# A change to a kernel

A Trainium2 kernel in raw Bass. Each change is traced through the code before it is run; then its result is given, and at the end why.

## The inputs

From the reference program:

~~~python
D_MODEL = 1024
BATCH = 1
SEQ = 128
DEPTH = 2
DEC_BATCH = 1
DEC_SEQ = 512
PAST_LEN = 128
GRID_W = 64
CONV_W = 256
CONV_K = 31
NA_HEADS = 4
NA_HEAD_DIM = 64
NA_W = NA_HEADS * NA_HEAD_DIM
NA_ROWS_MAX = 8
NA_COLS = 16
NA_QB = 16
NA_KB = NA_QB + NA_COLS
NA_CTX_QB = 128
DN_HEADS = 4
DN_DK = 128
DN_DV = 128
DN_QK_W = DN_HEADS * DN_DK
DN_V_W = DN_HEADS * DN_DV
DN_CONV_K = 5
DN_CHUNK = 64
ROPE_BASE = 10000.0
MIX_W = CONV_W + NA_W + DN_V_W
OFF_CONV = 0
OFF_NA = OFF_CONV + 2 * CONV_W
OFF_DN_QKV = OFF_NA + 3 * NA_W
OFF_DN_Z = OFF_DN_QKV + 2 * DN_QK_W + DN_V_W
OFF_DN_AB = OFF_DN_Z + DN_V_W
PROJ_W = OFF_DN_AB + 4 * DN_HEADS
N_GROUPS = 4
EXPERTS_PER_GROUP = 4
N_EXPERTS = N_GROUPS * EXPERTS_PER_GROUP
TOP_K = 2
D_EXPERT = 256
EPS = 1e-6
NEG_INF = -1e30
kernel_name = "hybrid_conv_natten_deltanet_hmoe_prefix_step"
~~~

The reference program's inputs, by name, type and shape:

~~~text
x_prompt: float32 [1, 128, 1024]
x_sample: float32 [1, 512, 1024]
cache_na_k: float32 [1, 2, 128, 4, 64]
cache_na_v: float32 [1, 2, 128, 4, 64]
state_delta: float32 [1, 2, 2, 4, 128, 128]
c: float32 [1, 1024]
c_ctx: float32 [1024]
w_mod: float32 [2, 1024, 6144]
b_mod: float32 [2, 6144]
g_norm1: float32 [2, 1024]
g_norm2: float32 [2, 1024]
w_in: float32 [2, 1024, 3344]
conv_a_w: float32 [2, 31, 256]
conv_a_b: float32 [2, 256]
ln_a_g: float32 [2, 256]
ln_a_b: float32 [2, 256]
na_rel_bias: float32 [2, 4, 15, 31]
dn_conv_w: float32 [2, 5, 1536]
dn_a_log: float32 [2, 2, 4]
dn_dt_bias: float32 [2, 2, 4]
dn_norm_g: float32 [2, 128]
w_out: float32 [2, 1024, 1024]
router_wg: float32 [2, 1024, 4]
router_bg: float32 [2, 4]
router_we: float32 [2, 1024, 16]
router_be: float32 [2, 16]
w1: float32 [2, 16, 1024, 256]
w3: float32 [2, 16, 1024, 256]
w2: float32 [2, 16, 256, 1024]
g_final: float32 [1024]
~~~

## The kernel

This version passes the check below. Parts that the changes do not touch are left out, as marked.

~~~python
from contextlib import ExitStack
import numpy as np
import concourse.bass as bass
from concourse import mybir
from concourse.alu_op_type import AluOpType as ALU
ACT = mybir.ActivationFunctionType
F32 = mybir.dt.float32
AX = mybir.AxisListType.X
P = 128
L = 2
D = 1024
KD = D // P
TS, TC = 512, 128
T = TS + TC
# ... lines 15 to 22 left out
NE, NG, EPG, FE = 16, 4, 4, 256
# ... lines 24 to 27 left out
CLEN = TS + CPAD + TC
DLEN = TS + DPAD + TC
DST = DLEN + 2
CU, SLEN = CLEN + 2 * CPAD, DLEN + 2 * DPAD
RO, CO = 15, 31
# ... lines 33 to 40 stand in the diff
R_LNG, R_LNB, R_DW, R_NG, R_GF = 128, 130, 132, 192, 193
NROW2 = 201 - 128
G_GLU, G_DN, G_Z, G_QK = 0, 4, 16, 20
G_ATT, G_CTX, G_OUT, G_MOE = 24, 40, 42, 50
G_ALL = G_MOE + KD
NPAIR = ((2 * T + NE * (P - 1)) // P + 1) // 2
NBLK = 2 * NPAIR
C_ID, C_PERM, C_ONE = 0, 128, 256
# ... lines 49 to 53 left out
C_IOTA = C_NEG + GRID
C_SC = C_IOTA + 4
# ... lines 56 to 62 stand in the diff
    c[:, C_ID:C_ID + P] = np.eye(P)
    c[i, C_PERM + (i ^ 32)] = 1.0
    c[:, C_ONE:C_ONE + P] = 1.0
    pos = np.arange(TS)
# ... lines 67 to 84 left out
    c[:, C_IOTA:C_IOTA + 4] = np.arange(4)
    c[:, C_SC] = EPS
    c[:, C_SC + 1] = -0.5 * np.log(DK)
    c[:, C_SC + 2] = 1.0
    c[:, C_THR:C_THR + NCH] = P * np.arange(NCH)
# ... lines 90 to 95 stand in the diff
        self.sem, self.per_layer, self.first = sem, per_layer, first
    def at(self, layer, n):
        return layer * self.per_layer + (n + self.first)
def build(nc, x_prompt, x_sample, cache_k, cache_v, state, c, c_ctx, w_mod, b_mod, g1, g2, w_in, conv_w,
          conv_b, ln_g, ln_b, rel_bias, dn_conv_w, a_log, dt_bias, norm_g, w_out, wg, bg, we, be, w1, w3, w2,
# ... lines 101 to 106 left out
    with ExitStack() as ctx:
        def sb(name, shape):
            return ctx.enter_context(nc.sbuf_tensor(name, shape, F32))
        def signal(name, per_layer, first=0):
            return Signal(ctx.enter_context(nc.semaphore(name)), per_layer, first)
        def heads(ap):
            return ap.rearrange("p (h n) -> p h n", h=4)
        ps = ctx.enter_context(nc.psum_tensor("ps", [P, 8 * 512], F32))
        ring = [sb(f"ring{i}", [P, SLOT]) for i in range(3)]
# ... lines 116 to 119 left out
        tok = sb("tok", [P, 2, NCH, DH * DK])
        zs = sb("zs", [P, DH, T])
        mixA = sb("mixA", [P, 2, CLEN])
        mixb_reg = sb("mixb_reg", [P, 2 * SLEN])
        mixB = mixb_reg[:, 0:2 * T].rearrange("p (t n) -> p t n", t=2)
# ... lines 125 to 131 stand in the diff
        prm = tmp_reg[:, 0:2 * P].rearrange("p (t n) -> p t n", t=2)
        cin_reg = sb("cin_reg", [P, 2 * CU])
        cin = cin_reg[:, :].rearrange("p (t n) -> p t n", t=2)
# ... lines 135 to 148 stand in the diff
        rbias = carve(20)
        wr = carve(KD * 20).rearrange("p (k n) -> p k n", k=KD)
        wab = carve(KD * 16).rearrange("p (k n) -> p k n", k=KD)
        st = carve(16)
        rt = small[:, at[0]:at[0] + 400]
# ... lines 154 to 163 left out
        def bank(b, n=512):
            return ps[:, 512 * b:512 * b + n]
        ident = cst[:, C_ID:C_ID + P]
# ... lines 167 to 199 left out
        blocks = ctx.enter_context(nc.sbuf_tensor("blocks", [P, NBLK + 1], mybir.dt.int32))
        zero = sb("zero", [P, P])
        xload = hreg[:, :].rearrange("p (c d) -> p c d", c=NCH)
        once = {n: ctx.enter_context(nc.semaphore(n)) for n in
# ... lines 204 to 212 stand in the diff
        bias_copied = signal("bias_copied", 16)
        bias_loaded = signal("bias_loaded", 32)
        kvc_loaded = signal("kvc_loaded", 32)
# ... lines 216 to 223 stand in the diff
        norm_ss = signal("norm_ss", 2)
        norm_r = signal("norm_r", 2)
# ... lines 226 to 231 left out
        v_done = signal("v_done", 1)
# ... lines 233 to 251 left out
        att_ptc = signal("att_ptc", 18)
        att_o = signal("att_o", 20)
        att_oc = signal("att_oc", 20)
# ... lines 255 to 311 left out
        xys_zeroed = ctx.enter_context(nc.semaphore("xys_zeroed"))
# ... lines 313 to 316 left out
        up_done = signal("up_done", NBLK, 2)
# ... lines 318 to 321 left out
        y_done = signal("y_done", NBLK, 2)
# ... lines 323 to 326 left out
        act_step = signal("act_step", ACT_STEPS)
# ... lines 328 to 331 left out
        def _(sp):
            sp.dma_start(cst[:, :], consts).then_inc(once["cst_loaded"], 16)
            sp.dma_start(xload[:, 0:4, :], x_sample[0].rearrange("(c p) d -> p c d", p=P)).then_inc(once["first_loaded"], 16)
            sp.dma_start(xload[:, 4, :], x_prompt[0]).then_inc(once["first_loaded"], 16)
            sp.dma_start(prm[0:8, 0, :], c[0].rearrange("(k p) -> k p", p=P)).then_inc(once["first_loaded"], 16)
            sp.dma_start(prm[8:16, 0, :], c_ctx.rearrange("(k p) -> k p", p=P)).then_inc(once["first_loaded"], 16)
            sp.wait_ge(once["pad_ready"], 1)
            for o in (0, GRID + NB):
                sp.dma_start(bias_pad.ap()[:, o:o + GRID], rst[0:GRID, 0:GRID]).then_inc(once["pads_written"], 16)
# ... lines 341 to 382 stand in the diff
                need(blocks_ready, 1)
                sp.sem_inc(once["sp_turns"], 1)
                e = sp.value_load(blocks[0:1, 1:2], min_val=0, max_val=NE - 1)
# ... lines 386 to 393 left out
                with sp.Fori(1, NPAIR) as pr:
                    with sp.If(pr * 2 < in_use):
                        for q in range(2):
                            e = sp.value_load(blocks[0:1, bass.ds(pr * 2 + q, 1)], min_val=0, max_val=NE - 1)
                            sp.wait_ge(up_done.sem, up_done.at(l, q - 1) + pr * 2)
                            up_load(q, e)
                            sp.wait_ge(xg_turned.sem, xg_turned.at(l, q) + pr * 2)
                            xg_load(1 - q, pr * 2 + q + 1)
                            sp.wait_ge(y_done.sem, y_done.at(l, q - 1) + pr * 2)
# ... lines 403 to 410 stand in the diff
                            sp.sem_inc(xg_loaded[q].sem, 16)
            sp.wait_ge(once["y_stored"], 32)
        @block.tensor
        def _(pe):
            mm = nc.tensor.matmul
            turn = nc.tensor.transpose
            pe.sem_inc(gemm_done.sem, 1)
            for s in (xg_turned, up_done, y_done):
                pe.sem_inc(s.sem, 2)
            pe.wait_ge(once["cst_loaded"], 16)
            pe.wait_ge(once["first_loaded"], 64)
            for k in range(KD):
                if k >= 2:
                    pe.wait_ge(once["x_turned"], k - 1)
# ... lines 425 to 427 left out
            turn(bank(4, 16), prm[0:16, 0, :], ident[0:16, 0:16]).then_inc(once["cond_turned"], 1)
            pe.wait_ge(once["x_turned"], KD)
            pe.wait_ge(once["cond_ready"], 1)
# ... lines 431 to 457 stand in the diff
                def norm_sums(n):
# ... lines 459 to 464 left out
                def gemm(g, lhs, rhs, nk=KD, before=None):
                    need(gemm_out[g % 2], g // 2)
                    o = gslot(g % 2)
                    for k in range(nk):
                        if before:
                            before(k)
                        mm(o[:, 0:TS], lhs(k), rhs(k)[:, 0:TS], start=k == 0, stop=k == nk - 1)
                        ins = mm(o[:, TS:T], lhs(k), rhs(k)[:, TS:T], start=k == 0, stop=k == nk - 1)
                    ins.then_inc(gemm_done.sem, 1)
# ... lines 474 to 482 stand in the diff
                                ins = mm(ps[:, 2048 + 256 * t:2304 + 256 * t], hT[:, k, t * P:(t + 1) * P], wt[:, k, :],
                                         start=k == 0, stop=k == KD - 1)
                        ins.then_inc(v_done.sem, 1)
                        continue
                    for m in range(4):
                        gemm(g, lambda k: wt[:, k, m * P:(m + 1) * P], lambda k: hT[:, k, :],
                             before=(lambda k: need(h_ready, k + 1)) if g == 0 else None)
# ... lines 490 to 519 left out
                def scores(i):
# ... lines 521 to 534 left out
                    ins.then_inc(gemm_done.sem, 1)
# ... lines 536 to 542 left out
                def values(i):
                    need(att_ptc, i + 1)
                    src = pT_[i % 2]
# ... lines 546 to 552 stand in the diff
                            for j in range(NCH):
                                va = vna[:, j, 64 * h:64 * h + 64] if j < 4 else kvc[1][:, 64 * h:64 * h + 64]
                                ins = mm(o, va, src[:, P * j:P * (j + 1)], start=j == 0, stop=j == NCH - 1)
                        else:
                            ins = mm(o, vna[:, 4, 64 * h:64 * h + 64], src[:, P * (h % 2):P * (h % 2 + 1)], start=True, stop=True)
                        ins.then_inc(att_o.sem, 1)
                need(kc_copied, 1)
                need(newk_copied, 1)
# ... lines 561 to 571 stand in the diff
                    mm(ps[:, a:a + TS], ones, tmp[:, t % 2, 0:TS], start=True, stop=True)
                    mm(ps[:, a + TS:a + T], ones, tmp[:, t % 2, TS + DPAD:DLEN], start=True, stop=True).then_inc(l2_ss.sem, 1)
                def rope(t):
# ... lines 575 to 577 left out
                    mm(bank(2 * (t % 2)), cst[:, C_PERM:C_PERM + P], dnT[:, t, 0:TS], start=True, stop=True)\
                        .then_inc(rope_mm.sem, 1)
                need(att_ptc, 18)
# ... lines 581 to 595 stand in the diff
                    if t < 2:
# ... lines 597 to 611 left out
                def cols(cc):
                    a = cc * P + (DPAD if cc == 4 else 0)
# ... lines 614 to 620 stand in the diff
                        for h in range(4):
                            gate = gsp[:, chunk(j, d), 4 * d + h:4 * d + h + 1]
                            ins = mm(bank(4 * d)[:, h * P:(h + 1) * P], gate.to_broadcast([P, P]), tri, start=True, stop=True)
# ... lines 624 to 705 left out
                def mix(k):
                    if k < 2:
                        return (mixA[:, k, 0:TS], mixA[:, k, TS + CPAD:CLEN])
                    if k < 4:
                        return (mixB[:, k - 2, 0:TS], mixB[:, k - 2, TS:T])
# ... lines 711 to 720 stand in the diff
                            need(mixc_ready, k - 3)
                        lhs = wt[:, k, (m % 4) * P:(m % 4 + 1) * P]
                        mm(gslot(gg % 2)[:, 0:TS], lhs, mix(k)[0], start=k == 0, stop=k == KD - 1)
                        ins = mm(gslot(gg % 2)[:, TS:T], lhs, mix(k)[1], start=k == 0, stop=k == KD - 1)
                    ins.then_inc(gemm_done.sem, 1)
# ... lines 726 to 732 left out
                pe.sem_inc(once["pe_turns"], 1)
# ... lines 734 to 759 left out
                def block(pr, q):
                    def at(n):
                        def wait(sig, base, step):
# ... lines 763 to 769 stand in the diff
                    ins.then_inc(up_done.sem, 1)
                    turn_block(1 - q, at(q))
                    here(hid_ready, q + 1, 2)
# ... lines 773 to 783 left out
                    ins.then_inc(y_done.sem, 1)
# ... lines 785 to 788 left out
                pe.sem_inc(once["pe_turns"], 1)
                in_use = pe.value_load(blocks[0:1, NBLK:NBLK + 1], min_val=1, max_val=NBLK)
                with pe.Fori(0, NPAIR) as pr:
# ... lines 792 to 794 left out
                    with pe.Else():
                        for sig, n in ((up_done, 0), (xg_turned, 1), (hid_turned, 0), (y_done, 0)):
                            pe.wait_ge(sig.sem, sig.at(l, n) + pr * 2)
                            pe.sem_inc(sig.sem, 2)
                need(comb_done, NCH)
                need(xg_copied, NBLK + 1)
                for k in range(KD):
# ... lines 802 to 804 left out
                    ins.then_inc(gemm_done.sem, 1)
# ... lines 806 to 810 left out
            for k in range(KD):
# ... lines 812 to 814 left out
                for t in range(NCH):
                    ins = turn(gslot(k % 2)[:, t * P:(t + 1) * P], xT[:, k, t * P:(t + 1) * P], ident)
                ins.then_inc(once["y_turned"], 1)
# ... lines 818 to 839 stand in the diff
                    (prm[R_G2:R_G2 + 8, 0, :], g2[l].rearrange("(r p) -> r p", p=P)),
# ... lines 841 to 854 left out
                ]
# ... lines 856 to 861 stand in the diff
                    for k in range(KD):
# ... lines 863 to 882 left out
                for t in range(2):
                    evac(G_GLU + t, dnT[:, 10 + t, 0:T], scale=0.5).then_inc(gemm_out[t].sem, 1)
                for t in range(2):
                    evac(G_GLU + 2 + t, zs[:, t, :], ACT.Tanh, 0.5).then_inc(gemm_out[t].sem, 1)
                def dn_silu_of(t):
# ... lines 888 to 890 left out
                    A_(dnT[:, t, 0:DLEN], tmp[:, t % 2, 0:DLEN], ACT.Silu).then_inc(dn_silu.sem, 1)
                need(pads_zeroed, 1)
                for t in range(12):
# ... lines 894 to 898 left out
                    A_(stage[t % 2][:, 2 * DPAD + TS:2 * DPAD + T], gslot(g % 2)[:, TS:T], ACT.Copy)\
                        .then_inc(gemm_out[g % 2].sem, 1)
# ... lines 901 to 903 left out
                for t in range(4):
                    evac(G_Z + t, zs[:, t, :], ACT.Silu).then_inc(gemm_out[t % 2].sem, 1)
# ... lines 906 to 908 left out
                A_(ab, ps[:, 3584:3664].rearrange("p (c n) -> p c n", c=NCH), ACT.Copy).then_inc(ab_copied.sem, 1)
# ... lines 910 to 912 left out
                for t in range(4):
                    evac(G_QK + t, qkT[:, t, :]).then_inc(gemm_out[t % 2].sem, 1)
                need(v_done, 1)
                A_(vna.rearrange("p t n -> p (t n)"), ps[:, 2048:2048 + NCH * NAW], ACT.Copy).then_inc(v_copied.sem, 1)
# ... lines 917 to 931 left out
                A_(kcT, ps[:, 2048:2048 + 256], ACT.Copy).then_inc(kc_copied.sem, 1)
                need(newk_turned, 1)
                A_(newk, ps[:, 2560:2560 + 256], ACT.Copy).then_inc(newk_copied.sem, 1)
# ... lines 935 to 941 left out
                for t in range(2):
                    need(ln_y, t + 1)
                    A_(mixA[:, t, :], mixA[:, t, :], ACT.Silu).then_inc(mixa_ready.sem, 1)
# ... lines 945 to 956 left out
                def att_copy(i):
# ... lines 958 to 961 left out
                    A_(pT_[i % 2][:, 0:n], ps[:, 2048:2048 + n], ACT.Copy).then_inc(att_ptc.sem, 1)
                def att_store(i):
                    for h in ([i % 4] if i < 16 else [2 * (i - 16), 2 * (i - 16) + 1]):
                        u = i if i < 16 else h + 16
# ... lines 966 to 972 stand in the diff
                        att_probs(i + 1)
                    att_copy(i)
# ... lines 975 to 980 stand in the diff
                            need(l2_ss, t - 1)
# ... lines 982 to 994 left out
                for t in range(8):
                    need(kv_turned, t + 1)
                    A_(tok[:, t // 4, :, P * (t % 4):P * (t % 4 + 1)],
                       ps[:, 2048 + 1024 * (t % 2):2048 + 1024 * (t % 2) + T].rearrange("p (c n) -> p c n", c=NCH),
                       ACT.Copy).then_inc(kv_copied.sem, 1)
# ... lines 1000 to 1003 left out
                for j in range(5):
# ... lines 1005 to 1016 left out
                    for n in range(1, LEV):
                        for d in range(2):
                            need(dn_w, 2 * (LEV - 1) * j + 2 * (n - 1) + d + 1)
                            A_(B[d]["W"], heads(bank(4 * d)), ACT.Copy).then_inc(dn_wc.sem, 1)
# ... lines 1021 to 1041 left out
                A_(lrow, ps[0:20, 3072:3072 + T], ACT.Copy).then_inc(logit_copied.sem, 1)
# ... lines 1043 to 1046 left out
                for c_ in range(NCH):
                    need(ht_turned, c_ + 1)
                    A_(htok[:, c_, :], ps[:, 1024 * (c_ % 2):1024 * (c_ % 2) + D], ACT.Copy).then_inc(ht_copied.sem, 1)
                def wait(pr, sig, base, step):
                    act.wait_ge(sig.sem, sig.at(l, base) + pr * step)
                def copy_tokens(pr, q):
                    wait(pr, xg_turned, q + 1, 2)
                    A_(xgT[q], ps[:, 0:D].rearrange("p (k n) -> p k n", k=KD), ACT.Copy).then_inc(xg_copied.sem, 1)
# ... lines 1055 to 1057 left out
                def block(pr, q):
                    wait(pr, up_done, q + 1, 2)
                    A_(sil, bank(2, FE), ACT.Silu).then_inc(sil_ready.sem, 1)
                    copy_tokens(pr + q, 1 - q)
                    wait(pr, hid_turned, q + 1, 2)
# ... lines 1063 to 1068 stand in the diff
                with act.Fori(0, NPAIR) as pr:
                    with act.If(pr * 2 < in_use):
                        block(pr, 0)
                        block(pr, 1)
                    with act.Else():
                        for sig, n in ((sil_ready, 0), (xg_copied, 1), (hid_copied, 0)):
                            wait(pr, sig, n, 2)
                            act.sem_inc(sig.sem, 2)
                        for q in range(2):
                            wait(pr, ys_stored[q], 0, 16)
                            act.sem_inc(ys_stored[q].sem, 16)
            assert n_step[0] == ACT_STEPS, n_step
            act.wait_ge(gemm_out[0].sem, gemm_out[0].at(L, 0))
            act.wait_ge(gemm_out[1].sem, gemm_out[1].at(L, 0))
# ... lines 1083 to 1097 left out
            act.wait_ge(newkv_stored.sem, 32 * L)
            act.wait_ge(state_stored.sem, 32 * L)
            act.wait_ge(once["y_stored"], 32)
        @block.vector
# ... lines 1102 to 1107 stand in the diff
                V.tensor_copy(xT[:, k, :], gslot(k % 2)).then_inc(once["x_turned"], 1)
            for s in gemm_out:
                dve.sem_inc(s.sem, 1)
            dve.sem_inc(y_out.sem, 2)
            for s in ys_stored:
                dve.sem_inc(s.sem, 16)
            dve.wait_ge(once["x_turned"], KD)
            dve.wait_ge(once["pads_written"], 32)
            for l in range(L):
                n_step = [0]
                def need(sig, n):
                    dve.wait_ge(sig.sem, sig.at(l, n))
                def count(ins):
                    n_step[0] += 1
                    ins.then_inc(dve_step.sem, 1)
                    return n_step[0]
                def step(ins):
                    need(dve_step, count(ins))
                need(gemm_done, 0)
# ... lines 1127 to 1146 stand in the diff
                def norm(n):
                    need(norm_r, n + 1)
# ... lines 1149 to 1152 left out
                for t in range(2):
# ... lines 1154 to 1156 left out
                    V.scalar_tensor_tensor(cin[:, t, 2 * CPAD + TS:2 * CPAD + T], zs[:, t, TS:T], 1.0,
                                           dnT[:, 10 + t, TS:T], ALU.add, ALU.mult).then_inc(conv_in.sem, 1)
                need(conv_in, 2)
                taps = [(k, t) for k in range(CK) for t in range(2)]
                last = [0, 0]
                def conv_tap():
# ... lines 1163 to 1166 left out
                    src = cin[:, t, k:k + CLEN]
# ... lines 1168 to 1172 left out
                for t in range(12):
# ... lines 1174 to 1177 left out
                    for k in range(DCK):
                        w = pT[:, R_DW + 12 * k + t:R_DW + 12 * k + t + 1]
                        src = stage[t % 2][:, k:k + DLEN]
# ... lines 1181 to 1198 left out
                V.tensor_tensor(gsp, ab[:, :, 0:8], row, ALU.add).then_inc(g_abs.sem, 1)
# ... lines 1200 to 1204 left out
                V.tensor_scalar(beta, beta, 0.5, 0.5, ALU.mult, ALU.add).then_inc(g_ready.sem, 1)
# ... lines 1206 to 1222 left out
                def att_scores(i):
# ... lines 1224 to 1228 left out
                    if i < 16:
# ... lines 1230 to 1232 left out
                        V.tensor_scalar(s[:, TS:T], o[:, TS:T], HD ** -0.5, None, ALU.mult).then_inc(gemm_out[gg % 2].sem, 1)
# ... lines 1234 to 1236 left out
                    else:
                        V.tensor_scalar(s[:, 0:P], o[:, 0:P], HD ** -0.5, None, ALU.mult)
                        V.tensor_scalar(s[:, P:2 * P], o[:, TS:T], HD ** -0.5, None, ALU.mult).then_inc(gemm_out[gg % 2].sem, 1)
# ... lines 1240 to 1243 left out
                def att_norm(i):
# ... lines 1245 to 1250 left out
                    else:
                        r = st[:, 12 + 2 * (i % 2):14 + 2 * (i % 2)]
                        step(V.reciprocal(r, r))
# ... lines 1254 to 1268 stand in the diff
                        V.tensor_tensor(dnT[:, t, TS + DPAD:DLEN], dnT[:, t, TS + DPAD:DLEN], rst[:, TS:T], ALU.mult)\
                            .then_inc(l2_x.sem, 1)
                    if t >= 1:
# ... lines 1272 to 1274 left out
                        if u:
# ... lines 1276 to 1286 stand in the diff
                V.tensor_tensor(ekd.rearrange("p (d c h) -> p d c h", d=2, c=NCH), tot,
# ... lines 1288 to 1305 left out
                for j in range(5):
# ... lines 1307 to 1320 left out
                    for d in range(2):
                        need(dn_c1, 2 * j + d + 1)
                        V.tensor_tensor(B[d]["X"], over_heads(ident), heads(bank(4 * d)), ALU.subtract)
                        V.tensor_tensor(B[d]["XT"], over_heads(ident), B[d]["Cs0"], ALU.subtract).then_inc(dn_x.sem, 1)
# ... lines 1325 to 1344 left out
                    for d in range(2):
# ... lines 1346 to 1355 left out
                        else:
                            need(dn_state, 2 * j + d)
                            V.tensor_tensor(out, out, heads(bank(4 * d + 3)), ALU.add).then_inc(dn_state.sem, 1)
# ... lines 1359 to 1373 left out
                def add_to_x(m, s, gain):
                    V.scalar_tensor_tensor(xT[:, m, 0:TS], gslot(s)[:, 0:TS], mod[:, gain + m, 0:1], xT[:, m, 0:TS],
                                           ALU.mult, ALU.add)
                    V.scalar_tensor_tensor(xT[:, m, TS:T], gslot(s)[:, TS:T], mod[:, gain + m, 1:2], xT[:, m, TS:T],
                                           ALU.mult, ALU.add).then_inc(gemm_out[s].sem, 1)
# ... lines 1379 to 1386 left out
                gates, lr, e4, mx, ci, mn = r(0, 16), r(80, 20), r(180, 4), rt[:, 200:205], r(205, 4), rt[:, 225:230]
# ... lines 1388 to 1418 left out
                V.tensor_tensor(rt[:, 0:80], oh[0], oh[1], ALU.add).then_inc(sel_ready.sem, 1)
# ... lines 1420 to 1456 left out
                def block(pr, q):
                    def wait(sig, base, step_):
                        dve.wait_ge(sig.sem, sig.at(l, base) + pr * step_)
# ... lines 1460 to 1499 left out
                def need(sig, n):
                    pool.wait_ge(sig.sem, sig.at(l, n))
# ... lines 1502 to 1566 left out
def kernel(**inputs):
# ... lines 1568 to 1571 left out
    for name in [*_INS, "constants"]:
# ... lines 1573 to 1575 left out
        args.append(nc.dram_tensor(f"in_{name}", a.shape, F32, kind="ExternalInput").ap())
    for name, shape in _OUTS:
        args.append(nc.dram_tensor(f"out_{name}", shape, F32, kind="ExternalOutput").ap())
# ... lines 1579 to 1583 left out
~~~

## The check

Each version is built for the chip and then run in the instruction-level simulator with its race detector on. The run must end, and the outputs must be finite and agree with the reference within bounds. A version can fail by a data race, a semaphore race, a deadlock, NaN or inf, wrong values, a read of memory that it has not written, or a refusal by the build. The simulator fills memory that was never written with NaN and refuses most reads of bytes that still belong to an earlier tile.

## Change 1, to the kernel above

~~~diff
--- before.py
+++ after.py
@@ -33,8 +33,29 @@
 LEV = 7
 IN_CHUNKS = [(0, 512), (1280, 512), (1792, 512), (2304, 512), (2816, 512), (512, 512), (1024, 256)]
 SLOT = KD * 512
-MOD_CHUNKS = [*range(4), *range(11, 19)]
-MOD_READ = {i: sum(j % 3 == i % 3 for j in MOD_CHUNKS if j <= i) for i in MOD_CHUNKS}
+NMOD, MOD_FIRST = 12, 4
+def mods_beside_attention(layer):
+    last = NMOD * (layer + 1) + (MOD_FIRST if layer + 1 < L else 0)
+    return list(range(NMOD * layer + MOD_FIRST, last))
+def ring_table():
+    slot, value, before, up_base = {}, {}, {}, []
+    count, held = [0, 0, 0], [None, None, None]
+    for layer in range(L):
+        items = [("in", layer, c) for c in range(7)]
+        items += [("mod", n) for n in mods_beside_attention(layer)] + [("out", layer, i) for i in range(2)]
+        if layer == 0:
+            items = [("mod", n) for n in range(MOD_FIRST)] + items
+        shift = (3 - len(items)) % 3
+        for i, item in enumerate(items):
+            s = (i + shift) % 3
+            count[s] += 16
+            slot[item], value[item], before[item] = s, count[s], held[s]
+            held[s] = item
+        up_base.append(list(count))
+        held = [("up", layer), ("up", layer), ("down", layer)]
+        for s in range(2):
+            count[s] += 32 * NPAIR
+    return slot, value, before, up_base
 PRM_DMAS = 17
 ACT_STEPS, DVE_STEPS, POOL_STEPS = 17, 222, 1
 R_BMOD, R_G1, R_G2, R_CW, R_CB = 0, 48, 56, 64, 126
@@ -56,7 +77,8 @@
 C_THR = C_SC + 4
 C_EXC = C_THR + NCH
 C_BLK = C_EXC + NE * NE
-NC = C_BLK + NBLK
+C_SEL = C_BLK + NBLK
+NC = C_SEL + 2
 def constants():
     c = np.zeros((P, NC), np.float32)
     i = np.arange(P)
@@ -90,6 +112,7 @@
     e = np.arange(NE)
     c[:, C_EXC:C_EXC + NE * NE] = (e[None, :] < e[:, None]).reshape(-1)
     c[:, C_BLK:C_BLK + NBLK] = np.arange(NBLK)
+    c[:, C_SEL:C_SEL + 2] = i[:, None] % 32 == np.arange(2)[None, :]
     return c
 class Signal:
     def __init__(self, sem, per_layer, first=0):
@@ -125,7 +148,7 @@
         stage = [mixb_reg[:, SLEN * i:SLEN * (i + 1)] for i in range(2)]
         cst = sb("cst", [P, NC])
         work = sb("work", [P, 6 * T])
-        small = sb("small", [P, 1110])
+        small = sb("small", [P, 1110 + 272])
         rst = sb("rst", [P, T])[:, :]
         tmp_reg = sb("tmp_reg", [P, 2 * CLEN])
         tmp = tmp_reg[:, :].rearrange("p (t n) -> p t n", t=2)
@@ -135,14 +158,16 @@
         S = [heads(cin_reg[:, 512 * d:512 * d + 512]) for d in range(2)]
         qkT = work[:, 0:4 * T].rearrange("p (t n) -> p t n", t=4)
         vna = work[:, 4 * T:4 * T + NCH * NAW].rearrange("p (t n) -> p t n", t=NCH)
-        mrow = [work[0:2, 512 * i:512 * i + 512] for i in range(4)]
+        first_rows = [work[:, 512 * i:512 * i + 512] for i in range(4)]
+        later_rows = [tmp_reg[:, 512 * i:512 * i + 512] for i in range(2)]
         lrow = work[0:20, 2048:2048 + T]
         at = [0]
         def carve(n):
             at[0] += n
             return small[:, at[0] - n:at[0]]
         pT = carve(201)
-        condT = carve(2 * KD)
+        condT = carve(32 * KD).rearrange("p (k m) -> p k m", k=KD)
+        mod_next = carve(8 * MOD_FIRST)
         mod = carve(96).rearrange("p (j c) -> p j c", c=2)
         A = [carve(2 * KD).rearrange("p (j c) -> p j c", c=2) for _ in range(2)]
         alog, dtb, ealog = carve(8), carve(8), carve(8)
@@ -204,9 +229,12 @@
                 ("first_loaded", "x_turned", "cond_ready", "pad_ready", "pads_written", "cst_loaded", "y_turned", "y_copied",
                  "y_stored", "pool_turns", "sp_turns", "pe_turns", "act_turns",
                  "dve_turns", "cond_turned", "fin_sq", "fin_ss", "fin_r", "fin_y", "pe_first")}
-        ring_loaded = [signal(f"ring_loaded{i}", 16 * 7 + 32 * n) for i, n in enumerate((NPAIR, NPAIR, 0))]
+        ring_loaded = [ctx.enter_context(nc.semaphore(f"ring_loaded{i}")) for i in range(3)]
+        slot_of, loaded_at, held_before, up_base = ring_table()
         w2_loaded = [signal(f"w2_loaded{i}", 16 * NPAIR) for i in range(2)]
-        mod_used = [signal(f"mod_used{i}", n) for i, n in enumerate((5, 3, 4))]
+        mod_used = ctx.enter_context(nc.semaphore("mod_used"))
+        mod_copied = ctx.enter_context(nc.semaphore("mod_copied"))
+        mod_turned = ctx.enter_context(nc.semaphore("mod_turned"))
         gemm_done = signal("gemm_done", G_ALL, 1)
         gemm_out = [signal(f"gemm_out{i}", G_ALL // 2, 1) for i in range(2)]
         prm_loaded = signal("prm_loaded", 16 * PRM_DMAS)
@@ -216,8 +244,6 @@
         state_loaded = signal("state_loaded", 32)
         prm_turned = signal("prm_turned", 1)
         pT_ready = signal("pT_ready", 1)
-        mod_copied = signal("mod_copied", 12)
-        mod_turned = signal("mod_turned", 12)
         mod_ready = signal("mod_ready", 1)
         mod2_ready = signal("mod2_ready", 1)
         sq_ready = signal("sq_ready", 2 * KD)
@@ -341,42 +367,50 @@
             for l in range(L):
                 def need(sig, n):
                     sp.wait_ge(sig.sem, sig.at(l, n))
-                for i in range(21):
-                    s = i % 3
-                    if i < 2:
-                        need(up_done, 0)
-                    elif i == 2:
-                        need(y_done, 0)
-                    elif i < 7:
-                        need(mod_used[s], MOD_READ[i - 3])
-                    elif i < 11:
-                        need(gemm_done, 4 * (i - 6))
-                    elif i < 13:
-                        need(gemm_done, G_Z + 4 * (i - 10))
-                    elif i == 13:
-                        need(v_done, 1)
-                    else:
-                        need(mod_used[s], MOD_READ[i - 3])
-                    if i < 4 or 11 <= i < 19:
-                        c_ = i if i < 4 else i - 7
-                        src, w = w_mod[l][:, 512 * c_:512 * c_ + 512], 512
-                    elif i < 11:
-                        o, w = IN_CHUNKS[i - 4]
+                def slot_free(item):
+                    if item is None:
+                        return
+                    if item[0] == "mod":
+                        sp.wait_ge(mod_used, item[1] + 1)
+                    elif item[0] == "in" and item[2] == 6:
+                        sp.wait_ge(v_done.sem, v_done.at(item[1], 1))
+                    elif item[0] == "in":
+                        sp.wait_ge(gemm_done.sem, gemm_done.at(item[1], 4 * (item[2] + 1)))
+                    elif item[0] == "up":
+                        sp.wait_ge(up_done.sem, up_done.at(item[1] + 1, 0))
+                    elif item[0] == "down":
+                        sp.wait_ge(y_done.sem, y_done.at(item[1] + 1, 0))
+                def ring_load(item):
+                    slot_free(held_before[item])
+                    w = 512
+                    if item[0] == "mod":
+                        src = w_mod[item[1] // NMOD][:, 512 * (item[1] % NMOD):512 * (item[1] % NMOD) + 512]
+                    elif item[0] == "in":
+                        o, w = IN_CHUNKS[item[2]]
                         src = w_in[l][:, o:o + w]
                     else:
-                        src, w = w_out[l][:, 512 * (i - 19):512 * (i - 18)], 512
-                    dst = ring[s][:, 0:KD * w].rearrange("p (k n) -> p k n", k=KD)
-                    sp.dma_start(dst, src.rearrange("(k p) n -> p k n", p=P)).then_inc(ring_loaded[s].sem, 16)
+                        src = w_out[l][:, 512 * item[2]:512 * item[2] + 512]
+                    dst = ring[slot_of[item]][:, 0:KD * w].rearrange("p (k n) -> p k n", k=KD)
+                    sp.dma_start(dst, src.rearrange("(k p) n -> p k n", p=P)).then_inc(ring_loaded[slot_of[item]], 16)
+                if l == 0:
+                    for n in range(MOD_FIRST):
+                        ring_load(("mod", n))
+                for c_ in range(7):
+                    ring_load(("in", l, c_))
+                for n in mods_beside_attention(l):
+                    ring_load(("mod", n))
+                for i in range(2):
+                    ring_load(("out", l, i))
                 def up_load(q, e):
                     dst = ring[q][:, :].rearrange("p (k m n) -> p m k n", k=KD, m=2)
                     for m, w in enumerate((w1, w3)):
-                        sp.dma_start(dst[:, m], w[l, e].rearrange("(k p) n -> p k n", p=P)).then_inc(ring_loaded[q].sem, 16)
+                        sp.dma_start(dst[:, m], w[l, e].rearrange("(k p) n -> p k n", p=P)).then_inc(ring_loaded[q], 16)
                 def down_load(q, e):
                     dst = ring[2][:, 2048 * q:2048 * q + 2048].rearrange("p (k n) -> p k n", k=FT)
                     sp.dma_start(dst, w2[l, e].rearrange("(k p) n -> p k n", p=P)).then_inc(w2_loaded[q].sem, 16)
                 def xg_load(q, b):
                     sp.dma_start(xg[q], xs[bass.ds(b * P, P), :]).then_inc(xg_loaded[q].sem, 16)
-                need(mod_used[0], MOD_READ[18])
+                slot_free(("mod", mods_beside_attention(l)[-1]))
                 up_load(0, 0)
                 need(gemm_done, G_OUT + 8)
                 down_load(0, 0)
@@ -403,8 +437,8 @@
                             down_load(q, e)
                     with sp.Else():
                         for q in range(2):
-                            sp.wait_ge(ring_loaded[q].sem, ring_loaded[q].at(l, 16 * 7) + pr * 32)
-                            sp.sem_inc(ring_loaded[q].sem, 32)
+                            sp.wait_ge(ring_loaded[q], up_base[l][q] + pr * 32)
+                            sp.sem_inc(ring_loaded[q], 32)
                             sp.wait_ge(w2_loaded[q].sem, w2_loaded[q].at(l, 0) + pr * 16)
                             sp.sem_inc(w2_loaded[q].sem, 16)
                             sp.wait_ge(xg_loaded[q].sem, xg_loaded[q].at(l, 16 * (1 - q)) + pr * 16)
@@ -431,27 +465,29 @@
             for l in range(L):
                 def need(sig, n):
                     pe.wait_ge(sig.sem, sig.at(l, n))
-                ct = condT.rearrange("p (c k) -> p c k", c=2)
-                def mod_rows(m, bnk):
-                    i = MOD_CHUNKS[m]
-                    need(ring_loaded[i % 3], 16 * (i // 3 + 1))
-                    w = ring[i % 3][:, 0:4096].rearrange("p (k n) -> p k n", k=KD)
+                def loaded(item):
+                    pe.wait_ge(ring_loaded[slot_of[item]], loaded_at[item])
+                    return ring[slot_of[item]]
+                def mod_rows(n, bnk):
+                    w = loaded(("mod", n))[:, 0:4096].rearrange("p (k n) -> p k n", k=KD)
                     for k in range(KD):
-                        ins = mm(bank(bnk)[0:2], ct[:, :, k], w[:, k, :], start=k == 0, stop=k == KD - 1)
-                    ins.then_inc(mod_used[i % 3].sem, 1)
-                def mod_turn(m, at_):
-                    need(mod_copied, m + 1)
-                    pe.sem_inc(once["pe_turns"], 1)
+                        j = k % 4
+                        ins = mm(bank(bnk)[32 * j:32 * j + 32], condT[:, k, :], w[:, k, :], start=k < 4, stop=k >= 4)
+                    ins.then_inc(mod_used, 1)
+                def mod_turn(n, rows_, at_):
+                    pe.wait_ge(mod_copied, n + 1)
                     for j in range(4):
-                        ins = turn(ps[:, at_ + 2 * j:at_ + 2 * j + 2], mrow[m % 4][:, P * j:P * (j + 1)], ident[0:2, 0:2])
-                    ins.then_inc(mod_turned.sem, 1)
-                for m in range(4):
-                    if m >= 2:
-                        need(mod_copied, m - 1)
-                    mod_rows(m, 4 + m % 2)
-                    if m:
-                        mod_turn(m - 1, 3072 + 8 * (m - 1))
-                mod_turn(3, 3072 + 24)
+                        ins = mm(ps[:, at_ + 2 * j:at_ + 2 * j + 2], rows_[:, P * j:P * (j + 1)], cst[:, C_SEL:C_SEL + 2],
+                                 start=True, stop=True)
+                    ins.then_inc(mod_turned, 1)
+                if l == 0:
+                    for n in range(MOD_FIRST):
+                        if n >= 2:
+                            pe.wait_ge(mod_copied, n - 1)
+                        mod_rows(n, 4 + n % 2)
+                        if n:
+                            mod_turn(n - 1, first_rows[n - 1], 3072 + 8 * (n - 1))
+                    mod_turn(3, first_rows[3], 3072 + 24)
                 need(prm_loaded, 16 * PRM_DMAS)
                 turn(bank(7, P), prm[:, 0, :], ident)
                 turn(ps[:, 3584 + P:3584 + P + NROW2], prm[0:NROW2, 1, :], ident[0:NROW2, 0:NROW2]).then_inc(prm_turned.sem, 1)
@@ -474,9 +510,7 @@
                 norm_sums(0)
                 g = 0
                 for ci, (o, w) in enumerate(IN_CHUNKS):
-                    s = (4 + ci) % 3
-                    need(ring_loaded[s], 16 * ((4 + ci) // 3 + 1))
-                    wt = ring[s][:, 0:KD * w].rearrange("p (k n) -> p k n", k=KD)
+                    wt = loaded(("in", l, ci))[:, 0:KD * w].rearrange("p (k n) -> p k n", k=KD)
                     if w == 256:
                         for t in range(NCH):
                             for k in range(KD):
@@ -546,7 +580,7 @@
                     for h in ([i % 4] if i < 16 else [2 * (i - 16), 2 * (i - 16) + 1]):
                         u = i if i < 16 else h + 16
                         r = slice(64 * (h % 2), 64 * (h % 2) + 64)
-                        o = ps[r, 512 * (6 + u % 2):512 * (6 + u % 2) + P]
+                        o = ps[r, 3072:3072 + P]
                         if u >= 2:
                             need(att_oc, u - 1)
                         if i < 16:
@@ -561,11 +595,16 @@
                 need(ln_r, 1)
                 scores(0)
                 scores(1)
+                beside = mods_beside_attention(l)
                 for i in range(18):
                     turn_probs(i)
                     if i + 2 < 18:
                         scores(i + 2)
                     values(i)
+                    if 2 <= i < 2 + len(beside):
+                        mod_turn(beside[i - 2], later_rows[i % 2], 2688 + 8 * (i - 2))
+                    if 1 <= i < 1 + len(beside):
+                        mod_rows(beside[i - 1], 7)
                 def l2_sums(t):
                     need(l2_sq, t + 1)
                     a = 2048 + 1024 * (t % 2)
@@ -581,15 +620,12 @@
                 need(att_oc, 20)
                 need(gemm_out[0], (G_CTX + 2) // 2)
                 need(gemm_out[1], (G_CTX + 2) // 2)
+                need(mod2_ready, 1)
                 for t in range(9):
                     if t < 8:
                         l2_sums(t)
                     if t >= 1:
                         rope(t - 1)
-                    if t >= 1:
-                        mod_turn(3 + t, 1536 + 8 * (t - 1))
-                    if t < 8:
-                        mod_rows(4 + t, 1)
                 for t in range(8):
                     if t < 4:
                         need(rope_x, 4 + t + 1)
@@ -614,7 +650,6 @@
                     return slice(a, a + P)
                 need(kv_copied, 8)
                 need(gc_exp, 1)
-                need(mod2_ready, 1)
                 def decay_rows(j):
                     for d in range(2):
                         tri = cst[:, (C_UP, C_LO)[d]:(C_UP, C_LO)[d] + P]
@@ -711,10 +746,8 @@
                     return (dnT[:, 4 + k, 0:TS], dnT[:, 4 + k, TS + DPAD:DLEN])
                 for m in range(KD):
                     gg = G_OUT + m
-                    s = (19 + m // 4) % 3
                     if m % 4 == 0:
-                        need(ring_loaded[s], 16 * ((19 + m // 4) // 3 + 1))
-                    wt = ring[s][:, 0:4096].rearrange("p (k n) -> p k n", k=KD)
+                        wt = loaded(("out", l, m // 4))[:, 0:4096].rearrange("p (k n) -> p k n", k=KD)
                     need(gemm_out[gg % 2], gg // 2)
                     for k in range(KD):
                         if m == 0 and k >= 4:
@@ -763,7 +796,7 @@
                             pe.wait_ge(sig.sem, sig.at(l, base) + (pr + n) * step)
                         return wait
                     here = at(0)
-                    here(ring_loaded[q], 16 * 7 + 32, 32)
+                    pe.wait_ge(ring_loaded[q], up_base[l][q] + 32 + pr * 32)
                     here(xg_copied, q + 1, 2)
                     for k in range(KD):
                         ins = mm(bank(2), xgT[q][:, k, :], ring[q][:, 512 * k:512 * k + 512], start=k == 0, stop=k == KD - 1)
@@ -818,22 +851,7 @@
         @block.scalar
         def _(act):
             A_ = nc.scalar.activation
-            act.wait_ge(once["cst_loaded"], 16)
-            act.wait_ge(once["cond_turned"], 1)
-            A_(condT, bank(4, 16), ACT.Silu).then_inc(once["cond_ready"], 1)
-            act.wait_ge(once["cond_ready"], 1)
-            act.wait_ge(once["x_turned"], KD)
-            act.wait_ge(once["pads_written"], 32)
-            for l in range(L):
-                n_step = [0]
-                def need(sig, n):
-                    act.wait_ge(sig.sem, sig.at(l, n))
-                def step(ins):
-                    n_step[0] += 1
-                    ins.then_inc(act_step.sem, 1)
-                    need(act_step, n_step[0])
-                need(gemm_out[0], 0)
-                need(gemm_out[1], 0)
+            def load_params(l):
                 loads = [
                     (prm[R_BMOD:R_BMOD + 48, 0, :], b_mod[l].rearrange("(r p) -> r p", p=P)),
                     (prm[R_G1:R_G1 + 8, 0, :], g1[l].rearrange("(r p) -> r p", p=P)),
@@ -856,6 +874,25 @@
                 assert len(loads) == PRM_DMAS
                 for dst, src in loads:
                     act.dma_start(dst, src).then_inc(prm_loaded.sem, 16)
+            act.wait_ge(once["cst_loaded"], 16)
+            act.wait_ge(once["cond_turned"], 1)
+            act.wait_ge(once["pad_ready"], 1)
+            A_(condT[:, :, 0:2], bank(4, 16).rearrange("p (c k) -> p k c", c=2), ACT.Silu).then_inc(once["cond_ready"], 1)
+            act.wait_ge(once["cond_ready"], 1)
+            act.wait_ge(once["x_turned"], KD)
+            act.wait_ge(once["pads_written"], 32)
+            for l in range(L):
+                n_step = [0]
+                def need(sig, n):
+                    act.wait_ge(sig.sem, sig.at(l, n))
+                def step(ins):
+                    n_step[0] += 1
+                    ins.then_inc(act_step.sem, 1)
+                    need(act_step, n_step[0])
+                need(gemm_out[0], 0)
+                need(gemm_out[1], 0)
+                if l == 0:
+                    load_params(0)
                 act.dma_start(bias_pad.ap()[:, GRID:GRID + NB],
                               rel_bias[l].rearrange("(a n) -> a n", a=1).to_broadcast([GRID, NB])).then_inc(bias_copied.sem, 16)
                 def norm(n):
@@ -966,7 +1003,7 @@
                         need(att_o, u + 1)
                         r = slice(64 * (h % 2), 64 * (h % 2) + 64)
                         t = slice((i // 4) * P, (i // 4 + 1) * P) if i < 16 else slice(TS, T)
-                        A_(mixB[r, h // 2, t], ps[r, 512 * (6 + u % 2):512 * (6 + u % 2) + P], ACT.Copy).then_inc(att_oc.sem, 1)
+                        A_(mixB[r, h // 2, t], ps[r, 3072:3072 + P], ACT.Copy).then_inc(att_oc.sem, 1)
                 att_probs(0)
                 for i in range(18):
                     if i + 1 < 18:
@@ -975,6 +1012,7 @@
                     if i >= 1:
                         att_store(i - 1)
                 att_store(17)
+                act.wait_ge(mod_turned, mods_beside_attention(l)[-1] + 1)
                 for t in range(9):
                     if t < 8:
                         if t >= 2:
@@ -1063,6 +1101,8 @@
                     A_(hidT, bank(3, FE), ACT.Copy).then_inc(hid_copied.sem, 1)
                     store(pr, q)
                 copy_tokens(0, 0)
+                if l + 1 < L:
+                    load_params(l + 1)
                 need(blocks_ready, 1)
                 act.sem_inc(once["act_turns"], 1)
                 in_use = act.value_load(blocks[0:1, NBLK:NBLK + 1], min_val=1, max_val=NBLK)
@@ -1102,6 +1142,7 @@
         def _(dve):
             V = nc.vector
             V.memset(zero[:, :], 0.0)
+            V.memset(condT[:, :, :], 0.0)
             V.memset(rst[:, 0:GRID], 0.0).then_inc(once["pad_ready"], 1)
             for k in range(KD):
                 dve.wait_ge(once["pe_first"], k + 1)
@@ -1127,20 +1168,20 @@
                 for s in stage:
                     V.memset(s, 0.0)
                 V.memset(cin_reg[:, :], 0.0).then_inc(pads_zeroed.sem, 1)
-                def mod_copy(m, bnk):
-                    i = MOD_CHUNKS[m]
-                    need(mod_used[i % 3], MOD_READ[i])
-                    if m >= 4:
-                        need(mod_turned, m - 3)
-                    V.tensor_copy(mrow[m % 4], bank(bnk)[0:2]).then_inc(mod_copied.sem, 1)
-                for m in range(4):
-                    mod_copy(m, 4 + m % 2)
+                def mod_copy(n, bnk, rows_):
+                    dve.wait_ge(mod_used, n + 1)
+                    V.tensor_copy(rows_, bank(bnk)).then_inc(mod_copied, 1)
+                if l == 0:
+                    for n in range(MOD_FIRST):
+                        mod_copy(n, 4 + n % 2, first_rows[n])
                 need(prm_turned, 1)
                 V.tensor_copy(pT, ps[:, 3584:3584 + 201]).then_inc(pT_ready.sem, 1)
                 need(pT_ready, 1)
-                need(mod_turned, 4)
+                if l == 0:
+                    dve.wait_ge(mod_turned, MOD_FIRST)
                 both = pT.rearrange("p (r a) -> p r a", a=1)
-                step(V.tensor_tensor(mod[:, 0:16, :], ps[:, 3072:3104].rearrange("p (j c) -> p j c", c=2),
+                first = ps[:, 3072:3104] if l == 0 else mod_next
+                step(V.tensor_tensor(mod[:, 0:16, :], first.rearrange("p (j c) -> p j c", c=2),
                                      both[:, 0:16].to_broadcast([P, 16, 2]), ALU.add))
                 V.scalar_tensor_tensor(A[0], mod[:, 8:16, :], 1.0, both[:, R_G1:R_G1 + KD].to_broadcast([P, KD, 2]),
                                        ALU.add, ALU.mult).then_inc(mod_ready.sem, 1)
@@ -1254,15 +1295,26 @@
                         for j in range(2):
                             ins = V.tensor_scalar(s[:, P * j:P * (j + 1)], s[:, P * j:P * (j + 1)], r[:, j:j + 1], None, ALU.mult)
                         ins.then_inc(att_n.sem, 1)
+                beside = mods_beside_attention(l)
                 att_scores(0)
                 for i in range(18):
                     if i + 1 < 18:
                         att_scores(i + 1)
                     att_norm(i)
+                    if 2 <= i < 2 + len(beside):
+                        if i >= 4:
+                            dve.wait_ge(mod_turned, beside[i - 4] + 1)
+                        mod_copy(beside[i - 2], 7, later_rows[i % 2])
+                need(att_ptc, 18)
+                dve.wait_ge(mod_turned, beside[-1] + 1)
+                if l + 1 < L:
+                    V.tensor_copy(mod_next, ps[:, 2752:2784])
+                step(V.tensor_tensor(mod[:, 16:48, :], ps[:, 2688:2752].rearrange("p (j c) -> p j c", c=2),
+                                     both[:, 16:48].to_broadcast([P, 32, 2]), ALU.add))
+                V.scalar_tensor_tensor(A[1], mod[:, 32:40, :], 1.0, both[:, R_G2:R_G2 + KD].to_broadcast([P, KD, 2]),
+                                       ALU.add, ALU.mult).then_inc(mod2_ready.sem, 1)
                 need(newkv_stored, 32)
                 for t in range(9):
-                    if t >= 1:
-                        mod_copy(3 + t, 1)
                     if t < 8:
                         need(l2_r, t + 1)
                         V.tensor_tensor(dnT[:, t, 0:TS], dnT[:, t, 0:TS], rst[:, 0:TS], ALU.mult)
@@ -1276,11 +1328,6 @@
                             need(rope_x, u)
                         step(V.tensor_tensor(rsin, bank(2 * (u % 2)), cst[:, C_SIN:C_SIN + TS], ALU.mult))
                         V.tensor_tensor(dnT[:, u, 0:TS], rcos[u % 2], rsin, ALU.add).then_inc(rope_x.sem, 1)
-                need(mod_turned, 12)
-                step(V.tensor_tensor(mod[:, 16:48, :], ps[:, 1536:1600].rearrange("p (j c) -> p j c", c=2),
-                                     both[:, 16:48].to_broadcast([P, 32, 2]), ALU.add))
-                V.scalar_tensor_tensor(A[1], mod[:, 32:40, :], 1.0, both[:, R_G2:R_G2 + KD].to_broadcast([P, KD, 2]),
-                                       ALU.add, ALU.mult).then_inc(mod2_ready.sem, 1)
                 need(gc_done, 1)
                 step(V.tensor_copy(gcum, ps[:, 0:80]))
                 tot = gcum[:, 40:80].rearrange("p (c d h) -> p d c h", c=NCH, d=2)
~~~

### Trace

1. Hunks in order.
- `ring_table()` replaces `MOD_CHUNKS`: slot, semaphore value and previous holder per ring load.
- `C_SEL`: two selector columns in `cst`; `small` grows by 272.
- `mrow` becomes `first_rows` (`work`) and `later_rows` (`tmp_reg`); `condT` becomes [P, 8, 32]; `mod_next` is new.
- `ring_loaded`, `mod_used`, `mod_copied`, `mod_turned` become absolute counters.
- SP: `ring_load`/`slot_free`; the wait before `up_load(0, 0)`; the Else counts.
- PE: `mod_rows` on four column tiles, `mod_turn` as a matmul; attention output fixed at bank 6; mod work moves into the attention loop (bank 7, columns 2688+); `need(mod2_ready, 1)` moves earlier.
- ACT: `load_params` moves; `condT` write; `att_store` reads bank 6; new `mod_turned` wait.
- DVE: `condT` memset; `mod_copy` beside attention; the `mod2_ready` block moves.

2. Ring table. Layer 0 has 4+7+12+2 = 25 items; shift = (−22) % 3 = 2, slot = (i+2)%3. Mods 0..3 take slots 2,0,1,2; mod 15 (i=22) slot 0; out0 slot 1; out1 slot 2. Layer 1 has 7+8+2 = 17 items, shift = (−14) % 3 = 1: in0 slot 1 (held "up"), in1 slot 2 ("down"), in2 slot 0 ("up"); mod 23 (i=14) slot 0; out0 slot 1; out1 slot 2. `up_load(0, 0)` writes slot 0 after `mod_used` ≥ 16 (layer 0) or 24 (layer 1), its last holder in both. `count[s] += 32 * NPAIR` matches 32 per pair on slots 0 and 1. The table is consistent.

3. `slot_free` for "in" chunk c waits `gemm_done.at(l, 4*(c+1))`. `G_GLU, G_DN, G_Z, G_QK = 0, 4, 16, 20` gives four gemms per chunk, chunk 5 ending at 24; chunk 6 uses `v_done`. Each wait names the last reader of the slot.

4. `mod_rows` accumulation. k=0..3 write partitions 32j..32j+31 with `start`, k=4..7 add. The Trainium skill, "PSUM — Partial Sum Buffer", states that a first matmul clears bits only for the quadrants it writes and that groups in different quadrants of a bank are independent. The output starts 0/32/64/96 are legal column tiles. `condT` columns 2..31 are zeroed by the memset before `pad_ready`, and ACT waits `pad_ready` before writing columns 0:2. All 128 partitions of the bank are written, so the full-bank `tensor_copy` reads nothing unwritten. The selector matmul sums partitions p%32 == c over four quadrants, which completes the sum over k. The arithmetic holds. `small`: +240 for `condT`, +32 for `mod_next`, 272 in all.

5. Attention output. Old: `ps[r, 512 * (6 + u % 2)...]`, alternating banks 6 and 7. New: `o = ps[r, 3072:3072 + P]`, with the wait unchanged: `if u >= 2: need(att_oc, u - 1)`. Do consecutive units now collide in bank 6? For i < 16, u = i, h = i%4, r = 64·(h%2), so u=0 uses partitions 0–63, u=1 uses 64–127, u=2 uses 0–63. For i=16, u=16,17 (h=0,1); for i=17, u=18,19 (h=2,3). Parity of u equals parity of h. u=2 waits `att_oc` ≥ 1, the copy of u=0, which held the same partitions. PE writing u=1 on quadrants 2–3 while ACT reads u=0 on quadrants 0–1 is the same bank in different quadrants, which the same page reports as running clean. Closed on partitions.

6. Bank 7 in the loop. PE at trip i: `mod_turn(beside[i-2])` waits `mod_copied` ≥ n+1, then `mod_rows(beside[i-1], 7)`. Trip 1: rows of 4, first use; earlier bank-7 readers include `pT` (3584..) and `ab_copied` (3584:3664). ACT's `ab` copy precedes its `kc_copied` increment, which PE waits on before the loop. Trip 2: turn of 4 waits `mod_copied` ≥ 5, then rows of 5 overwrite bank 7 after DVE's read. Trip 12: rows of 15; trip 13: turn of 15. Each overwrite follows the copy's increment.

7. Deadlock? DVE at trip i runs `att_scores(i+1)`, `att_norm(i)`, then `mod_copy(beside[i-2])`, needing PE trip i−1's `mod_rows`. PE trip i−1 needs `att_norm(i-1)` and the copy of beside[i−3], both in DVE trip i−1. PE trip i's turn needs DVE trip i, which needs `scores(i+1)` from PE trip i−1. SP's load of mod n waits `mod_used` for n−3, earlier on PE. No cycle forms.

8. `later_rows[i % 2]`: DVE rewrites a half at trip i after `mod_turned` ≥ beside[i−4]+1, the PE read at trip i−2. The next writer of `tmp` is ACT's l2 loop, behind `act.wait_ge(mod_turned, ...[-1] + 1)`. Earlier users of `tmp` (`dn_silu_of`, `prm`) precede attention; any layer-norm use is in lines left out.

9. `mod_turn` target: 2688 + 8(i−2) up to 2784, in bank 5 (2560–3071). Who else touches bank 5 during attention? `att_copy(i)`: `A_(pT_[i % 2][:, 0:n], ps[:, 2048:2048 + n], ACT.Copy)`. `values` reads `src[:, P*j:P*(j+1)]` for j < NCH = 5, so n = 640 for i < 16, columns 2048..2687; 2560..2687 lie in bank 5 on all 128 partitions. Bytes are disjoint from 2688+, the bank is shared. Order: PE trip i runs `values(i)`, which has `need(att_ptc, i + 1)`, so `att_copy(i)` has finished before `mod_turn` of trip i. `att_copy(i+1)` reads what `turn_probs(i+1)` writes, issued after `mod_turn`; matmuls complete in program order, so its increment follows. That wait is in lines left out, but the copy depends on that data. ACT reads and PE's bank-5 writes do not overlap. The `start=True` matmuls clear bits, not data, and nothing here accumulates in bank 5 on the printed lines.

10. DVE reads of bank 5 after the loop: `need(att_ptc, 18)` puts them after ACT's last copy, `mod_turned` after PE's last turn. PE's next write, `l2_sums` at 2048.., follows `need(mod2_ready, 1)`, incremented after both reads. `mod_next` holds beside[8..11] = mods 12..15 at 2752:2784, read in layer 1 many DVE instructions later. The one moved `step` keeps `DVE_STEPS`.

11. Early write of `mod[:, 16:48]` and `A[1]`: their previous-layer readers, on DVE and ACT, are in earlier phases, before this layer's attention. Removed waits (`mod_copied` in the l2 loop) guarded bank 1; banks 1 and 3 are no longer used for mods.

12. `load_params(l + 1)` now issues after `copy_tokens(0, 0)`, writing `prm` = `tmp_reg[:, 0:256]` and the left-out destinations such as `rbias`, `wr`. By then `xg_turned` ≥ 1 follows routing, so router reads are done. Is `tmp_reg` used in the expert loop, by `sil`, `hidT` or the combine? Those allocations are left out; the printed lines show no alias. In layer 1 PE reaches `prm` turn after `prm_loaded`, writing bank 7 after the MoE's final gemms.

13. Weighing. No printed line shows a certain fault. The riskiest new accesses are the bank-6 sharing, closed by `need(att_oc, u - 1)` with parity of partitions, and the bank-5 turns, closed by `need(att_ptc, i + 1)` and `need(att_ptc, 18)`. The open risk is the early parameter DMA against unseen buffers, which would be a data race. The version is expected to pass.

Verdict before the run: it passes the check (chance of passing: 62 in 100).

### Result

The version passed the check. It also gave the right result on a Trainium2 chip.

## Why change 1 passed

A near version failed with a data race:

~~~text
PsumBankConflict: PSUM bank conflict (core 0): DVE READ(ps) and the earlier Activation READ(ps) both use PSUM bank 5, partitions 0-31, and nothing orders them: the earlier instruction is Activation instruction #160 and engine DVE is only synchronized with Activation instructions through #159.
Prior Instruction I-6639 : ACT Activation wait:S[att_o]>=13 out=[dt.float32@hreg_set+1280:[[5120, 128], [1, 640]]] in=[dt.float32@ps_set+2048:[[4096, 128], [1, 640]], 0, 1, 0] func=ActivationFunctionType.Copy  update:S[att_ptc]++1
Current Instruction I-8441 : DVE TensorCopy wait:S[mod_turned]>=16 out=[dt.float32@small_set+457:[[1382, 128], [1, 32]]] in=[dt.float32@ps_set+2752:[[4096, 128], [1, 32]]] 
~~~

From that version to this one:

~~~diff
--- before.py
+++ after.py
@@ -1306,12 +1306,12 @@
                             dve.wait_ge(mod_turned, beside[i - 4] + 1)
                         mod_copy(beside[i - 2], 7, later_rows[i % 2])
-                    if i == 3 + len(beside):
-                        dve.wait_ge(mod_turned, beside[-1] + 1)
-                        if l + 1 < L:
-                            V.tensor_copy(mod_next, ps[:, 2752:2784])
-                        step(V.tensor_tensor(mod[:, 16:48, :], ps[:, 2688:2752].rearrange("p (j c) -> p j c", c=2),
-                                             both[:, 16:48].to_broadcast([P, 32, 2]), ALU.add))
-                        V.scalar_tensor_tensor(A[1], mod[:, 32:40, :], 1.0, both[:, R_G2:R_G2 + KD].to_broadcast([P, KD, 2]),
-                                               ALU.add, ALU.mult).then_inc(mod2_ready.sem, 1)
+                need(att_ptc, 18)
+                dve.wait_ge(mod_turned, beside[-1] + 1)
+                if l + 1 < L:
+                    V.tensor_copy(mod_next, ps[:, 2752:2784])
+                step(V.tensor_tensor(mod[:, 16:48, :], ps[:, 2688:2752].rearrange("p (j c) -> p j c", c=2),
+                                     both[:, 16:48].to_broadcast([P, 32, 2]), ALU.add))
+                V.scalar_tensor_tensor(A[1], mod[:, 32:40, :], 1.0, both[:, R_G2:R_G2 + KD].to_broadcast([P, KD, 2]),
+                                       ALU.add, ALU.mult).then_inc(mod2_ready.sem, 1)
                 need(newkv_stored, 32)
                 for t in range(9):
~~~

The easiest place to break is PSUM bank 5 (columns 2560–3071). The change parks the turned mod values there from `2688 + 8 * (i - 2)`, ending at 2784, while `att_copy` reads `ps[:, 2048:2048 + n]`, 640 columns in the message, so up to 2687. The bytes are disjoint, but the bank is shared. The rule comes from the Trainium skill, "PSUM — Partial Sum Buffer": two engines on one bank × quadrant collide, read against read included, even on disjoint columns. The message agrees.

`need(att_ptc, 18)` keeps it right: DVE reads `ps[:, 2752:2784]` and `ps[:, 2688:2752]` only after all 18 copies have incremented `att_ptc`.

The near version ran this block inside the loop at `i == 3 + len(beside)`, 15 in layer 0, behind `mod_turned` ≥ 16 with no `att_ptc` wait. I-8441 is `V.tensor_copy(mod_next, ps[:, 2752:2784])`: `small_set+457` is 201 + 256. I-6639 is an `att_copy`. `mod_turned` ≥ 16 follows `values(13)` and its `need(att_ptc, i + 1)`, so it covers copies 0 to 13 only. The unordered copy is likely `att_copy(14)`; its wait `att_o>=13` stands in left-out lines. The near version on a chip: not run.

The trace in hindsight. Steps 9 and 10 decided it: they treated bank 5 as shared despite disjoint bytes and closed DVE's reads with `need(att_ptc, 18)`, the line the near version lacks. One sentence of step 7 is too broad: the loads of mods 4 to 6 and 16 to 18 wait on `gemm_done` or `v_done` for an "in" chunk, not on `mod_used`; those reads are also earlier on PE, so its conclusion stands. Step 8 (layer-norm use of `tmp`), step 9 (the wait of `att_copy` on `turn_probs`) and step 12 (destinations of `load_params`, aliases of `tmp_reg`) rested on left-out lines. The race detector found nothing there, which settles those doubts for the check, including the early parameter DMA that step 13 left open. The separate chip run gave the right result.

To carry over. When a change places new data in spare columns of a PSUM bank that a loop also uses, list every engine that touches that bank × quadrant. Check that each new read waits on the other engine's last access there, reads included, not only on the writer of its own bytes.
